# A change to a kernel

A Trainium2 kernel in Tile. Each change is traced through the code before it is run; then its result is given, and at the end why.

## The inputs

From the reference program:

~~~python
D_MODEL = 1024
BATCH = 1
SEQ = 256
DEPTH = 1
CHUNK = 64
D_MIX = D_MODEL
N_GROUPS = 4
GROUP_W = D_MIX // N_GROUPS
HEAD_DIM = 64
FOX_HEADS = GROUP_W // HEAD_DIM
FOX_DH = HEAD_DIM
Q_BLOCK = 128
FOX_BIAS_INIT = 2.0
GDN_HEADS = GROUP_W // HEAD_DIM
GDN_DK = HEAD_DIM
GDN_DV = HEAD_DIM
GDN_CONV = 4
HG_HEADS = GROUP_W // HEAD_DIM
HG_DK = HEAD_DIM
HG_DV = HEAD_DIM
HG_KW = HG_HEADS * HG_DK
GLA_HEADS = GROUP_W // HEAD_DIM
GLA_DV = HEAD_DIM
GLA_DK = HEAD_DIM // 2
GLA_KW = GLA_HEADS * GLA_DK
GLA_RANK = 16
GLA_NORM = 16.0
LA_BLOCK = 16
D_FF = ((8 * D_MODEL // 3 + 255) // 256) * 256
FFN_CONV = 3
EPS = 1e-6
IN_SIZES = (
    3 * GROUP_W, FOX_HEADS,
    3 * GROUP_W, GDN_HEADS, GDN_HEADS, GROUP_W,
    HG_KW, HG_KW, GROUP_W, GROUP_W,
    2 * GLA_KW, GROUP_W, GLA_RANK, GROUP_W,
)
IN_COLS = sum(IN_SIZES)
DEPTH_2 = 2
N_A_LAYERS = DEPTH_2 // 2
N_B_LAYERS = DEPTH_2 - N_A_LAYERS
CONV_WIDTH = 3
N_HEADS = 8
HEAD_DIM_2 = D_MODEL // (2 * N_HEADS)
def setup_inputs(seed=0):
    out = dict(first_inputs(seed))
    for name, value in second_inputs(seed + 1).items():
        if name != "x":
            out[name + "_2"] = value
    return out
def setup_inputs(seed=0):
    import zlib
    import numpy as np
    out = dict(_drawn_inputs(seed))
    spreads = {}
    factors = {'fox_b_f': 67.952, 'gla_b_gk': 3.324, 'ffn_conv_b': 2.87, 'g_pre_ple_2': 4.64}
    for name, (base, spread) in spreads.items():
        noise = np.random.default_rng([zlib.crc32(name.encode()), seed]).standard_normal(out[name].shape)
        drawn = base * np.exp(spread * noise) if base else spread * noise
        out[name] = jnp.asarray(drawn.astype(out[name].dtype))
    for name, factor in factors.items():
        out[name] = (out[name] * factor).astype(out[name].dtype)
    return out
~~~

## The kernel

This version passes the check below. Parts that the changes do not touch are left out, as marked.

~~~python
import math
from contextlib import ExitStack
import numpy as np
import concourse.bass as bass
import concourse.tile as tile
from concourse import mybir
F32 = mybir.dt.float32
F32R = mybir.dt.float32r
I32 = mybir.dt.int32
AF = mybir.ActivationFunctionType
ALU = mybir.AluOpType
PSUM = bass.MemoryType.PSUM
P = 128
T = 256
# ... lines 15 to 20 left out
UW = 1024
# ... lines 22 to 24 left out
def in_col_tiles():
    o = {}
    off = 0
    for name, n in (("fq", 256), ("fk", 256), ("fv", 256), ("ff", 4), ("dq", 256), ("dk", 256),
                    ("dv", 256), ("db", 4), ("da", 4), ("dz", 256), ("hq", 256), ("hf", 256),
                    ("hi", 256), ("hg", 256), ("lq", 128), ("lk", 128), ("lv", 256), ("lgk", 16),
# ... lines 31 to 41 left out
PAR, NPAR = _layout([
# ... lines 43 to 46 left out
    ("fqn", 1), ("fkn", 1), ("fon", 1), ("don", 1), ("hon", 1), ("lon", 1),
# ... lines 48 to 51 left out
CON, NCON = _layout([
    ("ident", 128), ("bones", 128), ("fmask", 256), ("umask", 128),
# ... lines 54 to 57 left out
def build_consts():
# ... lines 59 to 66 left out
    put("ident", np.eye(P))
# ... lines 68 to 75 left out
    for n in (128, 32, 8):
        put(f"rs{n}", np.broadcast_to((t % n != 0)[None, :], (P, T)))
# ... lines 78 to 110 left out
class Stream:
# ... lines 112 to 122 left out
    def emit_unit(self):
        nc, u = self.nc, self.emitted
        while len(self.raws) <= u:
# ... lines 126 to 128 left out
        hi = self.hip.tile([P, UW], F32R, name=f"whi{u}", tag="whi")
        lo = self.lop.tile([P, UW], F32R, name=f"wlo{u}", tag="wlo")
        for a in range(0, valid, UW // 2):
            b = min(valid, a + UW // 2)
            nc.scalar.copy(hi[:, a:b], r[:, a:b])
        nc.vector.tensor_tensor(out=lo[:, :valid], in0=r[:, :valid], in1=hi[:, :valid].bitcast(F32),
                                op=ALU.subtract)
        self.units[u] = (hi, lo)
        self.emitted += 1
    def block(self, name, k, m, n=1):
        pos = len(self.order)
        u, o = divmod(pos * P, UW)
        while self.emitted < min(self.nu, u + self.ahead + 1):
# ... lines 142 to 145 left out
        hi, lo = self.units[u]
        return hi[:, o:o + P * n], lo[:, o:o + P * n]
class Net:
    def __init__(self, ctx, tc, xin, wst, par, con, con2, pin, lam, out, dbg=None):
# ... lines 150 to 162 left out
        self.con_t = cp.tile([P, NCON], F32, name="con")
# ... lines 164 to 175 left out
        nc.gpsimd.dma_start(self.con_t, con)
# ... lines 177 to 187 left out
    def con(self, name, i=0, n=None):
        o, w = CON[name]
        n = w if n is None else n
        return self.con_t[:, o + i:o + i + n]
# ... lines 192 to 197 left out
    def act(self, out, in_, func, **k):
        b = k.get("bias", 0.0)
        if isinstance(b, (int, float)) and b != 0.0:
            k["bias"] = self.bias(b)[:in_.shape[0]] if in_.shape[0] != P else self.bias(b)
        return self.nc.scalar.activation(out=out, in_=in_, func=func, **k)
    def tt(self, out, a, b, op):
        return self.nc.vector.tensor_tensor(out=out, in0=a, in1=b, op=op)
# ... lines 205 to 210 left out
    def mm(self, out, lhsT, rhs, start=True, stop=True):
        return self.nc.tensor.matmul(out, lhsT, rhs, start=start, stop=stop)
    def bank(self, tag, shape=(P, 2, T)):
        self.bank_i += 1
        return self.pp.tile(list(shape), F32, name=f"{tag}{self.bank_i}", tag=tag)
# ... lines 216 to 220 left out
    def mark(self, name):
        self.last = name
        if self.dbg is not None and "marks" in self.dbg:
            self.dbg["marks"].append((self.nc.next_id(), name))
# ... lines 225 to 229 left out
        if self.dbg is not None and name in self.dbg:
# ... lines 231 to 236 left out
    def gemm(self, name, banks, groups, xh, xl, kouter, K=KD, k0=0, klast=None):
        self.mark('gemm '+name)
        klast = K - 1 if klast is None else klast
        if kouter:
            for k in range(K):
                for ps, g in zip(banks, groups):
                    for j, m in enumerate(g):
                        self.mm3(ps[:, j], self.st.block(name, k, m), xh[:, k], xl[:, k],
                                 k == 0 and j == 0, k == K - 1 and j == len(g) - 1)
        else:
            for ps, g in zip(banks, groups):
                for j, m in enumerate(g):
                    for k in range(K):
                        self.mm3(ps[:, j], self.st.block(name, k, m), xh[:, k], xl[:, k], k == 0, k == K - 1)
    def gemm_tok(self, name, ps, m, xh, xl):
        self.mark('gemm_tok '+name)
        for k in range(KD):
            self.gemm_tok_k(name, ps, m, xh, xl, k)
    def gemm_tok_k(self, name, ps, m, xh, xl, k):
        wh, wl = self.st.block(name, k, m, 2)
        for b in range(2):
            c = slice(b * P, b * P + P)
            o = ps[:, b]
# ... lines 260 to 262 left out
    def split(self, hi, lo, src):
        self.nc.scalar.copy(hi, src)
        self.tt(lo, src, hi.bitcast(F32), ALU.subtract)
    def split_gain(self, gname, xh=None, xl=None):
        self.mark('split_gain ')
        xh = self.xh if xh is None else xh
        xl = self.xl if xl is None else xl
        for k in range(KD):
            self.split_gain_k(gname, k, xh, xl)
    def split_gain_k(self, gname, k, xh, xl):
        g = self.par(gname, k)
        self.act(xh[:, k], self.x[:, k], AF.Identity, scale=g)
        self.stt(xl[:, k], self.x[:, k], g, xh[:, k].bitcast(F32), ALU.mult, ALU.subtract)
    def rstd(self, rp, name, tp=None, tag="sq", tag0=None):
        self.mark('rstd ')
        nc = self.nc
        tp = rp if tp is None else tp
        kw = {} if tp is not rp else {"bufs": 2}
        acc = tp.tile([P, 2, T], F32, name=f"sacc_{name}", tag="sacc" if tp is rp else tag, **({} if tp is not rp else {"bufs": 1}))
        for j in range(4):
            if j == 0:
                self.act(acc, self.x[:, 0:2], AF.Square)
            else:
                sq = tp.tile([P, 2, T], F32, name=f"sq_{name}{j}", tag=tag, **kw)
                self.act(sq, self.x[:, 2 * j:2 * j + 2], AF.Square)
                self.tt(acc, acc, sq, ALU.add)
        a1 = tp.tile([P, T], F32, name=f"sa_{name}", tag=tag, **kw)
        self.tt(a1, acc[:, 0], acc[:, 1], ALU.add)
        ss = self.ring() if tag0 is None else self.bank(tag0)
        self.mm(ss[:, 0], self.ones, a1)
        return self.rsqrt(rp, ss[:, 0], [P, T], 1.0 / D, name)
    def rsqrt(self, rp, src, shape, scale, name, tag="rs", bufs=1, mul=None):
        r = rp.tile(shape, F32, name=f"r_{name}", tag=tag, bufs=bufs)
        self.act(r, src, AF.Ln, scale=scale, bias=EPS)
        self.act(r, r, AF.Exp, scale=-0.5)
        return r
    def two(self, r, n=2):
        return r.rearrange("p (a t) -> p a t", a=1).to_broadcast([P, n, T])
    def silu_inplace(self, tp, x, shape, name, tag):
        e = tp.tile(shape, F32, name=f"e_{name}", tag=tag)
        self.act(e, x, AF.Exp, scale=-1.0)
        self.ts(e, e, 1.0e18, ALU.min, 1.0, ALU.add)
        self.act(e, e, AF.Ln)
        self.act(e, e, AF.Exp, scale=-1.0)
        self.tt(x, x, e, ALU.mult)
    def mixers(self):
        tc = self.tc
        with ExitStack() as es:
            pool = lambda name, bufs: es.enter_context(tc.tile_pool(name=name, bufs=bufs))
            self.mx = pool("mx", 1)
            self.gp = pool("gp", 2)
            self.hp = pool("hp", 3)
            self.mh, self.ml = self.xh, self.xl
            self.in_proj()
            acc = self.bankacc()
            self.gemm_korder("w_out", acc, self.mh, self.ml, (0, 1, 4, 5, 6, 7, 2, 3))
            return acc
    def gemm_korder(self, name, acc, xh, xl, ks):
        self.mark("korder " + name)
        for i, k in enumerate(ks):
            for m in range(8):
                self.mm3(acc[m // 2][:, m % 2], self.st.block(name, k, m), xh[:, k], xl[:, k],
                         i == 0 and m % 2 == 0, i == len(ks) - 1 and m % 2 == 1)
# ... lines 326 to 332 stand in the diff
        for k in range(KD):
            self.split_gain_k("norm1", k, xh, xl)
# ... lines 335 to 345 stand in the diff
        nc.vector.tensor_copy(rcol, rc[:, 0:2])
        mq = mx.tile([P, 2, T], F32, name="mq")
        self.tt(mq[:, 0], bs[0][:, 0], rs, ALU.mult)
        self.stt(mq[:, 1], bs[0][:, 1], 32.0 ** -0.5, rs, ALU.mult, ALU.mult)
        self.misc(mq[:, 0])
        uu = [self.gdn_u(bs[i], nm) for i, nm in ((1, "k"), (2, "q"), (3, "v"))]
        threads = {"g": self.gdn(*uu)}
        res = {}
        def fm_step(nm, cols=(0, 1), scale=None, dst=None):
            b = self.bank("A")
            self.gemm(nm, [b], [cols], xh, xl, False)
            self.mark("evac " + nm)
            d = mx.tile([P, len(cols), T], F32, name=f"s_{nm}") if dst is None else dst
            self.tt(d, b[:, 0:len(cols)], self.two(rs, len(cols)), ALU.mult)
            res[nm] = d
        def tok_step(nm):
            b = self.bank("A")
            self.gemm_tok(nm, b, 0, xh, xl)
            v = self.x[:, 6:8] if nm == "fv" else mx.tile([P, 2, T], F32, name=f"v_{nm}")
            for j in range(2):
                self.act(v[:, j], b[:, j], AF.Copy, scale=rcol[:, j:j + 1])
# ... lines 367 to 388 stand in the diff
            self.zg[kt] = res[nm]
        for nm, kt in (("hg", 4), ("lg", 6), ("dz", 2)):
            steps.append(lambda nm=nm, kt=kt: gate(nm, kt))
        lab = {}
        rate = {"g": 6, "h": 6, "f": 5}
        def advance():
            for key in list(threads):
                for _ in range(rate[key]):
                    try:
                        if key in lab:
                            self.mark(lab[key])
                        next(threads[key])
                        lab[key] = self.last
                    except StopIteration:
                        del threads[key]
                        break
        for st in steps:
            st()
            advance()
        while threads:
            advance()
        for kt in (4, 6, 2):
            self.finish(kt)
        nc.sync.dma_start(self.x, self.xin)
    def finish(self, kt, gated=True):
        self.mark(f"finish{kt}")
        o = self.on[kt]
        if gated:
            self.tt(o, o, self.zg[kt], ALU.mult)
        self.split(self.mh[:, kt:kt + 2], self.ml[:, kt:kt + 2], o)
    def headnorm(self, bank, gname, kt, tp):
        self.mark("headnorm " + gname)
        gp = self.gp
        sq = gp.tile([P, 2, T], F32, name=f"hn{kt}", tag="t" + tp)
        self.act(sq, bank, AF.Square)
        yield
        ms = self.bank(tp)
        self.mm(ms, self.con("bones"), sq)
# ... lines 427 to 433 stand in the diff
        self.on[kt] = o
        yield
    def misc(self, m):
        self.mark("misc ")
        mx, gp = self.mx, self.gp
        w = gp.tile([P, T], F32, name="mw", tag="t1", bufs=2)
        self.ts(w, m, self.par("mbias"), ALU.add, self.con("sgn"), ALU.mult)
        a = gp.tile([P, T], F32, name="ma", tag="t1", bufs=2)
        self.act(a, w, AF.Abs)
        self.act(a, a, AF.Exp, scale=-1.0)
        self.act(a, a, AF.Ln, bias=1.0)
        self.stt(a, w, 0.0, a, ALU.max, ALU.add)
        sc = mx.tile([P, 1], F32, name="msc")
        self.act(sc, self.par("alog"), AF.Exp)
        self.ts(sc, sc, -1.0, ALU.mult)
        self.ts(a, a, sc, ALU.mult)
# ... lines 450 to 457 stand in the diff
        self.tt(u[:, :, 3:], bank, self.rsb, ALU.mult)
        return u
    def gdn_conv(self, u, t0, nm):
        self.mark("gdn_conv " + nm)
        v = self.gp.tile([P, 2, T], F32, name=f"dc{nm}", tag=f"dc{nm}", bufs=1)
        w = lambda h, j: self.par("dconv", 4 * (t0 + h) + j)
        for h in range(2):
            self.act(v[:, h], u[:, h, 3:], AF.Copy, scale=w(h, 3))
        for j in (2, 1, 0):
            for h in range(2):
                self.stt(v[:, h], u[:, h, j:j + T], w(h, j), v[:, h], ALU.mult, ALU.add)
        yield
        self.silu_inplace(self.gp, v, [P, 2, T], f"dc{nm}", "tg")
        yield
        return v
    def l2(self, x, name):
        gp = self.gp
        sq = gp.tile([P, 2, T], F32, name=f"l2{name}", tag="tg")
        self.act(sq, x, AF.Square)
        ms = self.bank("g")
        self.mm(ms, self.con("bones"), sq)
        yield
        r = self.rsqrt(gp, ms, [P, 2, T], 1.0, f"l2{name}", tag="tg", bufs=2)
        yield
        return r
    def gdn(self, uk, uq, uv):
        nc, mx, gp = self.nc, self.mx, self.gp
# ... lines 485 to 493 stand in the diff
        kq = mx.tile([P, 2, 2, T], F32, name="kq", tag="X4", bufs=2)
        rk = yield from self.l2(k, "k")
        self.tt(k, k, rk, ALU.mult)
        bb = self.bank("g")
        for t in range(2):
# ... lines 499 to 506 stand in the diff
        Dm = mx.tile([P, 4, 2, P], F32, name="Dm", tag="X4", bufs=2)
        eg = gp.tile([P, 4, P], F32, name="eg", tag="dcq", bufs=1)
        wc = mx.tile([P, 4], F32, name="wc")
        for hp in range(2):
            gb = self.bank("g")
            for j in range(2):
                self.mm(gb[:, j], self.con("sel", (2 * hp + j) * P, P)[0:4], self.C[0:4])
            for j in range(2):
                h = 2 * hp + j
                for b in range(2):
                    self.stt(Dm[:, h, b], gb[:, j, b * P:b * P + P], ng[:, b, h:h + 1], self.con("umask"),
                             ALU.add, ALU.min)
            self.act(Dm[:, 2 * hp:2 * hp + 2], Dm[:, 2 * hp:2 * hp + 2], AF.Exp)
            self.act(eg[:, 2 * hp:2 * hp + 2], gb[:, :, P:], AF.Exp)
            self.tt(wc[:, 2 * hp:2 * hp + 2], gb[:, :, P - 1], ng[:, 0, 2 * hp:2 * hp + 2], ALU.add)
            yield
        self.act(wc, wc, AF.Exp)
# ... lines 524 to 547 left out
        Nc = mx.tile([P, 2, 4, 32], F32, name="Nc")
        for b in range(2):
            for g in range(4):
                s = slice(32 * g, 32 * g + 32)
                nc.any.tensor_copy(Nc[s, b], UK[s, :, 2 * P * b + 32 * g:2 * P * b + 32 * g + 32])
        yield
        self.mark("gdn inv")
        V = {}
        def bmat(b, l):
            B = gp.tile([P, 4, 32], F32, name=f"Bm{b}{l}", tag=f"Bm{b}", bufs=2)
            msk = self.con("gm", 32 * l, 32).rearrange("p (a r) -> p a r", a=1).to_broadcast([P, 4, 32])
            self.tt(B, Nc[:, b], msk, ALU.mult)
            return B
        idm = self.con("i32").rearrange("p (a r) -> p a r", a=1).to_broadcast([P, 4, 32])
# ... lines 562 to 568 stand in the diff
                Bl[b] = bmat(b, l)
                L[b] = gp.tile([P, 4, 32], F32, name=f"L{b}{l}", tag=f"L{b}", bufs=1)
                nc.vector.transpose(out=L[b].rearrange("p a r -> p (a r)"), in_=V[b].rearrange("p a r -> p (a r)"))
            yield
            for b in range(2):
                pw = self.bank("g", (P, 4, 32))
                for h in range(4):
                    for g in range(4):
                        s = slice(32 * g, 32 * g + 32)
                        self.mm(pw[s, h], Bl[b][s, h], L[b][s, h])
                W[b] = gp.tile([P, 4, 32], F32, name=f"W{b}{l}", tag=f"W{b}", bufs=1)
                nc.scalar.copy(W[b], pw)
            yield
            for b in range(2):
                pv = self.bank("g", (P, 4, 32))
                for h in range(4):
                    for g in range(4):
                        s = slice(32 * g, 32 * g + 32)
                        self.mm(pv[s, h], W[b][s, h], V[b][s, h])
                vn = gp.tile([P, 4, 32], F32, name=f"V{b}{l}", tag=f"V{b}", bufs=2)
                self.tt(vn, V[b], pv, ALU.subtract)
                V[b] = vn
# ... lines 591 to 605 stand in the diff
        for b in range(2):
            if b == 1:
                px = self.bank("g", (P, 4, 64))
                for h in range(4):
                    self.mm(px[:, h], UK[:, h, P:2 * P], X[:, 0, h])
                self.tt(R[:, 1], R[:, 1], px, ALU.subtract)
                yield
            for i in range(4):
                s = slice(32 * i, 32 * i + 32)
                if i > 0:
                    pr = self.bank("g", (P, 4, 64))
                    for h in range(4):
                        self.mm(pr[s, h], UK[0:32 * i, h, 2 * P * b + 32 * i:2 * P * b + 32 * i + 32], X[0:32 * i, b, h])
                    self.tt(R[s, b], R[s, b], pr[s], ALU.subtract)
                px = self.bank("g", (P, 4, 64))
                for h in range(4):
                    self.mm(px[s, h], V[b][s, h], R[s, b, h])
                nc.scalar.copy(X[s, b], px[s])
                yield
                if b == 0:
                    qk_part(i)
                    yield
        ob = self.bank("g")
        for h in range(4):
            o = ob[64 * (h % 2):64 * (h % 2) + 64, h // 2]
            self.mm(o, X[:, 0, h], UQ[:, h, 0:2 * P], True, False)
            self.mm(o[:, P:], X[:, 1, h], UQ[:, h, 2 * P:], False, True)
# ... lines 633 to 644 stand in the diff
        head = (lambda e, j: 2 * j + e) if wide else (lambda e, j: 2 * e + j)
        hsl = (lambda e: slice(e, None, 2)) if wide else (lambda e: slice(2 * e, 2 * e + 2))
        AT = mx.tile([P, 4, 3 * P], F32, name=f"AT{pre}", tag="AT", bufs=4)
        nc.gpsimd.memset(AT, 0.0)
        acc = mx.tile([P, 2, 4, 32], F32, name=f"acc{pre}", tag="lacc", bufs=2)
        lows, mids = [], []
# ... lines 651 to 657 stand in the diff
            for e in range(2):
                pp = slice(64 * e, 64 * e + 64)
                for j in range(2):
# ... lines 661 to 667 stand in the diff
                    for b in range(2):
                        for g in range(4):
                            c = slice(b * P + 32 * g, b * P + 32 * g + 32)
                            self.mm(lows[e][32 * g:32 * g + 32, lv % 3, j, b], lhs[pp, j if wide else 0, c],
                                    rhs[pp, j, c])
        def low_take(l0):
            for j in range(l0, l0 + 3):
                msk = self.con("hm", 32 * j, 32)
                for e in range(2):
                    src = lows[e][:, j % 3].rearrange("p t b r -> p (t b) r")
                    if j == 0:
                        self.tt(acc[:, e], src, bc(msk, 4), ALU.mult)
                    else:
                        nc.vector.copy_predicated(acc[:, e], bc(msk.bitcast(I32), 4), src)
        for i, h in enumerate((128, 64, 32, 16, 8, 4, 2, 1)):
            if h in (128, 32, 8):
# ... lines 684 to 690 stand in the diff
                self.act(wf[:, :, 0], wf[:, :, 0], AF.Exp)
                self.act(wf[:, :, 1], gf[:, :, 1], AF.Exp)
            else:
                gff = g.rearrange("p t (n c) -> p (t n) c", c=2 * h)
                self.tt(W.rearrange("p t (n c) -> p (t n) c", c=2 * h), gff,
                        gff[:, :, h - 1:h].to_broadcast([P, nb, 2 * h]), ALU.subtract)
                self.act(wf[:, :, 0], wf[:, :, 0], AF.Exp, scale=-1.0)
                self.act(wf[:, :, 1], wf[:, :, 1], AF.Exp)
            yield
            if wide:
# ... lines 701 to 718 stand in the diff
            elif h == 32:
                for b in range(2):
                    for g2 in (0, 2):
                        c = b * P + 32 * g2
                        pairs(lambda e, j, l, r: self.mm(mids[e][32 * g2:32 * g2 + 32, j, b, 64:96], l, r), W, Wr,
                              slice(c, c + 32), slice(c + 32, c + 64))
                at4 = AT.rearrange("p h (b c) -> p h b c", c=P)
                for e in range(2):
                    nc.scalar.copy(at4[0:64, hsl(e), 0::2, 64:P], mids[e][0:64, :, :, 0:64])
                    for g2 in (0, 2):
                        s = slice(32 * g2, 32 * g2 + 32)
                        nc.any.tensor_copy(at4[s, hsl(e), 0::2, 32 * g2 + 32:32 * g2 + 64], mids[e][s, :, :, 64:96])
            else:
                lv = {16: 0, 8: 1, 4: 2, 2: 3, 1: 4}[h]
                low_mm(lv, W, Wr)
                if lv == 2:
                    yield
                    low_take(0)
            yield
        low_mm(5, k, q)
        yield
        low_take(3)
        yield
        order = "p (t e) r -> p e t r" if wide else "p (e t) r -> p e t r"
        for g in range(4):
            s = slice(32 * g, 32 * g + 32)
            for b in range(2):
                nc.any.tensor_copy(
# ... lines 747 to 759 stand in the diff
        lbp = self.par("hlb", 0, 2)
        lb = mx.tile([P, 2], F32, name="lb")
        sm = mx.tile([P, 2], F32, name="lbs")
        om = mx.tile([P, 2], F32, name="lbo")
        lo = mx.tile([P, 2], F32, name="lbl")
        self.tt(lb, lbp, lbp, ALU.subtract)
        self.act(lb, lb, AF.Exp)
        nc.vector.reciprocal(sm, lb)
        self.tt(sm, sm, lb, ALU.mult)
        self.tt(lb, sm, sm, ALU.subtract)
        self.ts(om, lb, -1.0, ALU.mult, 1.0, ALU.add)
        self.act(lo, om, AF.Ln)
        sh = [P, 2, T]
        e = gp.tile(sh, F32, name="hfe", tag="th")
        self.act(e, u, AF.Abs)
        self.act(e, e, AF.Exp, scale=-1.0)
        self.act(e, e, AF.Ln, bias=1.0)
        yield
        ls = mx.tile(sh, F32, name="hls")
        self.stt(ls, u, 0.0, e, ALU.min, ALU.subtract)
        self.tt(u, ls, u, ALU.subtract)
        yield
        for t in range(2):
            self.act(u[:, t], u[:, t], AF.Exp, bias=lo[:, t:t + 1])
        r = gp.tile(sh, F32, name="hfr", tag="th")
        self.ts(r, ls, -43.0, ALU.max)
        self.act(r, r, AF.Exp, scale=-1.0)
        for t in range(2):
            self.act(r[:, t], r[:, t], AF.Ln, scale=lb[:, t:t + 1], bias=om[:, t:t + 1])
        yield
        self.tt(ls, ls, r, ALU.add)
        q0 = gp.tile(sh, F32, name="hq0", tag="th")
        self.act(q0, q, AF.Exp, scale=-1.0)
        self.ts(q0, q0, 1.0e18, ALU.min, 1.0, ALU.add)
        self.act(q0, q0, AF.Ln)
# ... lines 795 to 805 stand in the diff
        yield
        e = gp.tile([P, T], F32, name="le", tag="t1", bufs=2)
        self.act(e, u, AF.Abs)
        self.act(e, e, AF.Exp, scale=-1.0)
        self.act(e, e, AF.Ln, bias=1.0)
        a = mx.tile([P, 1, T], F32, name="lla")
        self.stt(a[:, 0], u, 0.0, e, ALU.min, ALU.subtract)
        self.ts(a[:, 0], a[:, 0], 1.0 / 16.0, ALU.mult)
        yield
# ... lines 815 to 823 stand in the diff
        gq = mx.tile([P, 1], F32, name="fgq")
        self.ts(gq, self.par("fqn"), 0.125, ALU.mult)
        for x, g, nm in ((q, gq, "q"), (k, self.par("fkn"), "k")):
            sq = gp.tile([P, 2, T], F32, name=f"fx{nm}", tag="tf")
            self.act(sq, x, AF.Square)
            ms = self.bank("f")
            self.mm(ms, self.con("bones"), sq)
            yield
            r = self.rsqrt(gp, ms, [P, 2, T], 1.0 / 64, f"fx{nm}", tag="tf", bufs=2)
            self.stt(x, x, g, r, ALU.mult, ALU.mult)
            yield
        mxs = mx.tile([P, 4, 2], F32, name="fmx")
        sm = mx.tile([P, 4, 2], F32, name="fsm")
        PT = mx.tile([P, 4, 3 * P], F32, name="fPT", tag="AT", bufs=4)
        Pms = {}
        def soft(h):
            t, p0 = h // 2, 64 * (h % 2)
            pp = slice(p0, p0 + 64)
            ps = self.bank("f", (P, 3 * P))
            sel = self.con("sel", h * P, P)[64:128] if h % 2 else self.con("self", t * P, P)[0:64]
            cr = self.C[64:128] if h % 2 else self.C[0:64]
            self.mm(ps[:, P:], q[pp, t, P:], k[pp, t], True, False)
            self.mm(ps[:, P:], sel, cr, False, True)
            self.mm(ps[:, 0:P], q[pp, t, 0:P], k[pp, t, 0:P], True, False)
            self.mm(ps[:, 0:P], sel, cr[:, 0:P], False, True)
            yield
            Pm = Pms[h] = gp.tile([P, 3 * P], F32, name=f"fP{h}", tag="fP", bufs=2)
            for i, (c, msk) in enumerate(((slice(0, P), self.con("fmask", P, P)), (slice(P, 3 * P), self.con("fmask")))):
                dst = Pm[:, c]
                nc.vector.tensor_tensor_reduce(out=dst, in0=ps[:, c], in1=msk, scale=-1.0, scalar=3.0e38, op0=ALU.add,
                                               op1=ALU.min, accum_out=mxs[:, h, i:i + 1])
                self.act(dst, dst, AF.Exp, scale=-1.0, bias=mxs[:, h, i:i + 1], accum_out=sm[:, h, i:i + 1])
# ... lines 856 to 860 left out
        def turn(h):
            pt = self.bank("f", (P, 3, P))
            for j in range(3):
                nc.tensor.transpose(pt[:, j], Pms[h][:, j * P:j * P + P], self.con("ident"))
            nc.any.tensor_copy(PT[:, h], pt.rearrange("p a b -> p (a b)"))
        for h in range(4):
            yield from soft(h)
            turn(h)
            yield
        ob = self.bank("f")
        for h in range(4):
            o = ob[64 * (h % 2):64 * (h % 2) + 64, h // 2]
# ... lines 873 to 875 left out
        yield from self.headnorm(ob, "fon", 0, "f")
    def add_plain(self, acc, gname):
        self.mark('add_plain ')
        for j in range(4):
            self.tt(self.x[:, 2 * j:2 * j + 2], self.x[:, 2 * j:2 * j + 2], acc[j], ALU.add)
            for k in (2 * j, 2 * j + 1):
                self.split_gain_k(gname, k, self.xh, self.xl)
    def add_normed(self, rp, parts, gpost, gpres, name, filler=None, final=False):
        self.mark("add_normed " + name)
# ... lines 885 to 894 left out
        self.mark("add_normed2 " + name)
# ... lines 896 to 909 left out
    def ffn(self, name, cname, taps, bias, mid=None):
        self.mark('ffn '+name)
        nc, tc = self.nc, self.tc
        acc = None
        with ExitStack() as es:
            wk = es.enter_context(tc.tile_pool(name=f"wk_{name}", bufs=2))
# ... lines 916 to 920 left out
            def up_mm(i):
                self.mark(f"{name}_up{i}")
                ps = self.ring()
                for h in range(2):
                    for k in range(KD):
                        self.mm3(ps[:, h], self.st.block(name + "_up", k, h * NFF + i), self.xh[:, k],
                                 self.xl[:, k], k == 0, k == KD - 1)
                return ps
            def up_post(i, ps):
                self.mark(f"{name}_post{i}")
                u = U[i % 3]
                self.tt(u[:, :, 2:], ps, st["rsb"], ALU.mult)
# ... lines 933 to 951 left out
            def down(i):
                self.mark(f"{name}_down{i}")
# ... lines 954 to 957 left out
            st["rsb"] = self.two(self.rstd(wk, name))
            self.mark("ffn " + name)
            banks = [self.ring() for _ in range(NK)]
# ... lines 961 to 979 left out
    def shortconv(self):
        self.mark('shortconv ')
        nc, tc = self.nc, self.tc
        with ExitStack() as es:
            wk = es.enter_context(tc.tile_pool(name="wk_sc", bufs=2))
# ... lines 985 to 990 left out
            r = self.rstd(wk, "sc")
# ... lines 992 to 994 left out
            self.mark("shortconv")
            banks = [self.ring() for _ in range(3)]
            def post(j, b):
                gc, uu, gb = b
                p = wk.tile([P, 2, T], F32, name=f"scp{j}", tag="scp")
                self.tt(p, gc, st["r2"], ALU.mult)
# ... lines 1001 to 1009 left out
                self.tt(v, v, gb, ALU.mult)
# ... lines 1011 to 1027 left out
            for j in range(1, 4):
                b = []
                for c in (1, 2, 0):
                    ps = self.ring()
                    self.gemm("w_sc_in", [ps], [(8 * c + 2 * j, 8 * c + 2 * j + 1)], self.xh, self.xl, False)
                    b.append(ps)
# ... lines 1034 to 1037 left out
    def ple_proj(self, i, half):
        ph, pl = self.ph[i]
        banks = [self.ring() for _ in range(2)]
        g = [(4 * half, 4 * half + 1), (4 * half + 2, 4 * half + 3)]
        self.gemm(f"ple_proj{i}", banks, g, ph, pl, False, K=2)
        for b, (m, _) in zip(banks, g):
            self.nc.scalar.copy(self.pr[i][:, m:m + 2], b)
# ... lines 1045 to 1053 left out
    def ple(self, i, wk):
        pr = self.pr[i]
        y = []
        rs = self.rstd(wk, f"ple{i}")
        banks = [self.ring() for _ in range(2)]
        self.gemm(f"ple_gate{i}", banks, [(0, 1), (2, 3)], self.xh, self.xl, True)
        def post(k, n, ps):
            g = wk.tile([P, n, T], F32, name=f"pg{i}{k}", bufs=1)
            self.tt(g, ps[:, 0:n], self.two(rs, n), ALU.mult)
# ... lines 1063 to 1069 left out
        for m in ((4, 5), (6,), (7,)):
            ps = self.ring()
            self.gemm(f"ple_gate{i}", [ps], [m], self.xh, self.xl, False)
            post(m[0], len(m), ps)
        return y
    def bias_setup(self, bp, part):
# ... lines 1076 to 1078 left out
        self.mark("bias_anti")
# ... lines 1080 to 1084 left out
    def bias_tables(self, bp, tp):
        self.mark('bias_tables ')
        nc = self.nc
        ps = self.ring((P, 512))
# ... lines 1089 to 1091 left out
        self.mm(ps[0:8, 0:384], self.par("relb", 0, 8)[0:32], con2("onehot")[0:32])
        t = tp.tile([P, 384], F32, name="btab")
        self.tt(t[0:8], ps[0:8, 0:384], con2("brow")[0:8], ALU.add)
# ... lines 1095 to 1102 left out
        nc.scalar.dma_start(lam, self.lam_in.rearrange("(a b) c -> a b c", a=1).to_broadcast([P, 4, 64]))
# ... lines 1104 to 1107 left out
        self.act(s, s, AF.Exp)
# ... lines 1109 to 1113 left out
    def diff_attn(self, kvh, kvl):
        nc, tc = self.nc, self.tc
        with ExitStack() as es:
            wk = es.enter_context(tc.tile_pool(name="wk_da", bufs=2))
            vt = wk.tile([P, 2, 8, P], F32, name="vt", bufs=1)
# ... lines 1119 to 1122 left out
            def evac_qk(hp, pk, pq):
                for nm, ps, r in (("k", pk, "r"), ("q", pq, "r8")):
                    t = wk.tile([P, 2, T], F32, name=f"{nm}t{hp}", tag=nm + "t")
                    self.tt(t, ps, self.two(st[r]), ALU.mult)
                    for j in range(2):
                        qk[nm, 2 * hp + j] = t[:, j]
            def v_evac(c, ps):
                for b in range(2):
                    self.act(vt[:, b, 2 * c:2 * c + 2].rearrange("p a b -> p (a b)"), ps[:, b], AF.Copy,
                             scale=st["rcol"][:, b:b + 1])
                st["v"].add(c)
            def attn(h):
                q, k = qk["q", h], qk["k", h]
                self.mark(f"attn{h}")
                tag = "gh"[h % 2]
                sb = [self.bank(tag, (P, 3 * P)) for _ in range(2)]
# ... lines 1139 to 1147 left out
                for qb, cc, bias in cs:
                    for m in range(2):
# ... lines 1150 to 1152 left out
                        self.act(dst, dst, AF.Exp, scale=-1.0, bias=mx[:, qb, m:m + 1],
# ... lines 1154 to 1158 left out
                for qb, c, _ in cs:
# ... lines 1160 to 1163 left out
                for j in range(3):
                    nc.tensor.transpose(pt[:, j], at[:, j * P:j * P + P], self.con("ident"))
                aT = wk.tile([P, 3, P], F32, name=f"daT{h}", tag="daT")
                nc.scalar.copy(aT, pt)
                yield
                while h // 2 not in st["v"]:
                    yield
                po = self.bank("f", (P, 2, T))
                self.mm(po[:, 0], vt[:, 0, h], aT[:, 0:2].rearrange("p a b -> p (a b)"), True, False)
                self.mm(po[:, 0, P:], vt[:, 1, h], aT[:, 2], False, True)
# ... lines 1174 to 1184 left out
            r = self.rstd(wk, "da")
# ... lines 1186 to 1188 left out
            rc = self.ring((P, 512))
            for b in range(2):
                self.mm(rc[:, b:b + 1], r[:, b * P:b * P + P], self.con("ident", 0, 1))
            rcol = wk.tile([P, 2], F32, name="rcol2", bufs=1)
            nc.vector.tensor_copy(rcol, rc[:, 0:2])
            st["rcol"] = rcol
            self.mark("da_kouter")
# ... lines 1196 to 1205 left out
            threads = [attn(h) for h in range(2)]
            lab = {}
            def advance(n):
                for t in list(threads):
                    for _ in range(n):
                        try:
                            if id(t) in lab:
                                self.mark(lab[id(t)])
                            next(t)
                            lab[id(t)] = self.last
                        except StopIteration:
                            threads.remove(t)
                            break
            def v_step(c):
                self.mark(f"da_v{c}")
                ps = self.bank("A")
                self.gemm_tok("w_kv", ps, 8 + 2 * c, kvh, kvl)
                v_evac(c, ps)
            for hp in range(1, 4):
                self.mark(f"da_qk{hp}")
                pk, pq = self.bank("A"), self.bank("A")
                self.gemm("w_kv", [pk], [(2 * hp, 2 * hp + 1)], kvh, kvl, False)
                advance(3)
                self.mark(f"da_qk{hp}")
                self.gemm("w_q", [pq], [(2 * hp, 2 * hp + 1)], self.xh, self.xl, False)
                evac_qk(hp, pk, pq)
                advance(3)
                threads.append(attn(2 * hp))
                threads.append(attn(2 * hp + 1))
                v_step(hp)
                advance(3)
            while threads:
                advance(1)
            self.acc_tags, self.ring_tags = "AAgg", "hf"
# ... lines 1240 to 1242 left out
    def run(self):
# ... lines 1244 to 1270 left out
        for i in range(2):
            with ExitStack() as es:
                wk = es.enter_context(tc.tile_pool(name=f"wk_ple{i}", bufs=1))
# ... lines 1274 to 1292 left out
def pack_params(I):
# ... lines 1294 to 1305 left out
    for n, s in (("fqn", "fox_qn_g"), ("fkn", "fox_kn_g"), ("fon", "fox_on_g"), ("don", "gdn_on_g"),
                 ("hon", "hg_on_g"), ("lon", "gla_on_g")):
# ... lines 1308 to 1351 left out
    per = CW // P
# ... lines 1353 to 1355 left out
def build(nc, dbg_names=(), marks=None):
    def dram(name, shape, kind="ExternalInput"):
        return nc.dram_tensor(name, list(shape), F32, kind=kind).ap()
    args = [dram("xin", (P, KD, T)), dram("wst", (NCHUNK, P, CW)), dram("par", (P, NPAR)),
            dram("con", (P, NCON)), dram("con2", (P, NCON2)), dram("pin", (2, P, 2, T)), dram("lam", (4, 64)),
# ... lines 1361 to 1369 left out
def host_arrays(I, order):
    con, con2 = build_consts()
    return {"xin": fm(I["x"][0]), "wst": pack_weights(I, order), "par": pack_params(I), "con": con, "con2": con2,
            "pin": np.stack([fm(I["p_2"][i, 0]) for i in range(2)]),
            "lam": np.ascontiguousarray(I["diff_lambda_2"][0])}
def kernel(**inputs):
    import concourse.bacc as bacc
    from concourse.bass_utils import run_bass_kernel_spmd
    I = {k: np.asarray(v) for k, v in inputs.items()}
# ... lines 1379 to 1383 left out
~~~

## The check

Each version is built for the chip and then run in the instruction-level simulator with its race detector on. The run must end, and the outputs must be finite and agree with the reference within bounds. A version can fail by a data race, a semaphore race, a deadlock, NaN or inf, wrong values, a read of memory that it has not written, or a refusal by the build. The simulator fills memory that was never written with NaN and refuses most reads of bytes that still belong to an earlier tile. Tile gives a tile its slot at its first write; tiles of one tag take their slots in the order in which the code first writes them, while other ready work may be reordered; a deadlock over slots is found when the kernel is built.

## Change 1, to the kernel above

~~~diff
--- before.py
+++ after.py
@@ -326,7 +326,7 @@
     def in_proj(self):
         nc = self.nc
         xh, xl, mx, gp = self.xh, self.xl, self.mx, self.gp
-        bs = [self.bank(t) for t in "ffAA"]
+        bs = [self.bank(t) for t in "AAgh"]
         names = [("misc", 0), ("lq", 0), ("dk", 0), ("dk", 1), ("dq", 0), ("dq", 1), ("dv", 0), ("dv", 1)]
         self.mark("proj0")
         self.st.ahead = 0
@@ -335,11 +335,13 @@
             for j, (nm, m) in enumerate(names):
                 self.mm3(bs[j // 2][:, j % 2], self.st.block(nm, k, m), xh[:, k], xl[:, k],
                          k == 0 and j % 2 == 0, k == KD - 1 and j % 2 == 1)
+            if k == 5:
+                rs = self.rstd(mx, "n1", gp, "tg", "f")
+                self.mark("proj0")
         self.st.ahead = 3
-        rs = self.rstd(mx, "n1", gp, "tg", "g")
         rsb = self.two(rs)
         self.rs, self.rsb = rs, rsb
-        rc = self.bank("h", (P, 512))
+        rc = self.bank("f", (P, 512))
         for b in range(2):
             self.mm(rc[:, b:b + 1], rs[:, b * P:b * P + P], self.con("ident", 0, 1))
         rcol = mx.tile([P, 2], F32, name="rcol")
@@ -367,22 +369,22 @@
             res[nm] = v
         def start(which):
             if which == "h":
-                def hg():
-                    yield from self.hgrn(res["hf"], res["hq"], res["hi"])
+                threads["h"] = self.hgrn(res["hf"], res["hq"], res["hi"])
+            else:
+                def lf():
                     yield from self.gla(mq, res)
-                threads["h"] = hg()
-            else:
-                def fox():
+                    while "fv" not in res:
+                        yield
                     yield from self.fox(res["fq"], res["fk"], res["fv"])
                     self.finish(0, False)
                     yield
-                threads["f"] = fox()
-        fqk = mx.tile([P, 2, 2, T], F32, name="fqk", tag="X4", bufs=2)
+                threads["f"] = lf()
+        fqk = mx.tile([P, 2, 2, T], F32, name="fqk")
         self.zg = {}
-        steps = [lambda: fm_step("hf"), lambda: fm_step("hq"), lambda: tok_step("hi"), lambda: start("h"),
+        steps = [lambda: fm_step("lk", (0,)), lambda: tok_step("lv"), lambda: start("f"),
+                 lambda: fm_step("hf"), lambda: fm_step("hq"), lambda: tok_step("hi"), lambda: start("h"),
                  lambda: fm_step("fq", dst=fqk[:, 0]), lambda: fm_step("fk", dst=fqk[:, 1]),
-                 lambda: tok_step("fv"), lambda: start("f"),
-                 lambda: fm_step("lk", (0,)), lambda: tok_step("lv")]
+                 lambda: tok_step("fv")]
         def gate(nm, kt):
             fm_step(nm, dst=self.x[:, kt - 2:kt])
             self.silu_inplace(self.gp, res[nm], [P, 2, T], f"z{nm}", "tf")
@@ -427,7 +429,7 @@
         yield
         r = self.rsqrt(gp, ms, [P, 2, T], 1.0 / 64, f"hn{kt}", tag="t" + tp, bufs=2)
         yield
-        o = self.mx.tile([P, 2, T], F32, name=f"on{kt}", tag="on", bufs=4)
+        o = self.mx.tile([P, 2, T], F32, name=f"on{kt}", tag="on", bufs=3)
         self.stt(o, bank, self.par(gname), r, ALU.mult, ALU.mult)
         if not hasattr(self, "on"):
             self.on = {}
@@ -450,8 +452,8 @@
         self.C = mx.tile([P, T], F32, name="mC")
         self.nc.vector.tensor_tensor_scan(out=self.C, data0=self.con("rstm"), data1=a, initial=0.0,
                                           op0=ALU.mult, op1=ALU.add)
-        self.beta = mx.tile([P, T], F32, name="mbeta")
-        self.act(self.beta[32:36], a[32:36], AF.Exp)
+        self.act(self.C[32:36], a[32:36], AF.Exp)
+        self.beta = self.C
     def gdn_u(self, bank, nm):
         u = self.gp.tile([P, 2, T + 3], F32, name=f"du{nm}", tag="du", bufs=3)
         self.nc.gpsimd.memset(u[:, :, 0:3], 0.0)
@@ -485,9 +487,13 @@
         k = yield from self.gdn_conv(uk, 2, "k")
         self.mark("gdn a")
         gc = self.bank("g", (P, 512))
+        gb = self.bank("g", (P, 512))
         for b in range(2):
             self.mm(gc[:, 4 * b:4 * b + 4], self.C[0:4, b * P:b * P + P], self.con("ident", 0, 4)[0:4])
+            self.mm(gb[:, 4 * b:4 * b + 4], self.beta[32:36, b * P:b * P + P], self.con("ident", 32, 4)[32:36])
         ng = mx.tile([P, 2, 4], F32, name="ng")
+        bcol = mx.tile([P, 8], F32, name="bcol")
+        nc.vector.tensor_copy(bcol, gb[:, 0:8])
         self.ts(ng, gc[:, 0:8].rearrange("p (b h) -> p b h", b=2), -1.0, ALU.mult)
         q = yield from self.gdn_conv(uq, 0, "q")
         self.mark("gdn b")
@@ -499,8 +505,6 @@
             self.mm(bb[:, t], self.con("selb", t * P, P)[32:36], self.beta[32:36])
         self.tt(kq[:, :, 0], k, bb, ALU.mult)
         yield
-        bs = gp.tile([P, 2, T], F32, name="bs", tag="tg")
-        nc.scalar.copy(bs, bb)
         rq = yield from self.l2(q, "q")
         self.stt(kq[:, :, 1], q, 0.125, rq, ALU.mult, ALU.mult)
         self.mark("gdn c")
@@ -562,7 +566,6 @@
         for b in range(2):
             V[b] = gp.tile([P, 4, 32], F32, name=f"V{b}0", tag=f"V{b}", bufs=2)
             self.tt(V[b], idm, bmat(b, 0), ALU.subtract)
-        R = mx.tile([P, 2, 4, 64], F32, name="dR")
         for l in range(1, 5):
             L, Bl, W = {}, {}, {}
             for b in range(2):
@@ -591,15 +594,15 @@
             yield
             if l == 1:
                 v = yield from self.gdn_conv(uv, 4, "v")
-                self.tt(v, v, bs, ALU.mult)
-                yield
             elif l == 2:
+                R = gp.tile([P, 2, 4, 64], F32, name="dR", tag="du", bufs=3)
                 vt = self.bank("g", (P, 2, 4, 64))
                 for b in range(2):
                     for t in range(2):
                         nc.tensor.transpose(vt[:, b, 2 * t:2 * t + 2].rearrange("p h e -> p (h e)"),
                                             v[:, t, b * P:b * P + P], self.con("ident"))
-                nc.scalar.copy(R, vt)
+                self.tt(R.rearrange("p b h e -> p (b h) e"), vt.rearrange("p b h e -> p (b h) e"),
+                        bcol.rearrange("p (a c) -> p a c", c=1).to_broadcast([P, 8, 64]), ALU.mult)
                 yield
         self.mark("gdn solve")
         X = gp.tile([P, 2, 4, 64], F32, name="dX", tag="dcv", bufs=1)
@@ -633,12 +636,12 @@
         yield
         yield from self.headnorm(ob, "don", 2, "g")
     def scan(self, a, n2, pre, n):
-        g = self.hp.tile([P, n2, T], F32, name=f"G{pre}{n}", tag="G", bufs=2)
+        g = self.hp.tile([P, n2, T], F32, name=f"G{pre}{n}", tag="G" + pre, bufs=2)
         for t in range(n2):
             self.nc.vector.tensor_tensor_scan(out=g[:, t], data0=self.con(f"rs{n}"), data1=a[:, t],
                                               initial=0.0, op0=ALU.mult, op1=ALU.add)
         return g
-    def linattn(self, q, k, a, v, n2, pre, gname, kt):
+    def linattn(self, q, k, a, v, n2, pre, gname, kt, tg):
         self.mark("linattn " + pre)
         nc, mx, hp = self.nc, self.mx, self.hp
         wide = n2 == 2
@@ -651,7 +654,7 @@
         bc = lambda m, n: m.rearrange("p (a r) -> p a r", a=1).to_broadcast([P, n, 32])
         flat = lambda x, h: x.rearrange("p t (n c h) -> p (t n) c h", c=2, h=h)
         if not wide:
-            wj = [mx.tile([P, 2, T], F32, name=f"wj{i}") for i in range(2)]
+            wj = [mx.tile([P, 2, T], F32, name="wj")]
             for w in wj:
                 nc.gpsimd.memset(w, 0.0)
         def pairs(out, lhs, rhs, lsl, rsl):
@@ -661,7 +664,7 @@
                     out(e, j, lhs[pp, j if wide else 0, lsl], rhs[pp, j, rsl])
         def low_mm(lv, lhs, rhs):
             if lv % 3 == 0:
-                lows[:] = [self.bank("h", (P, 3, 2, 2, 32)) for _ in range(2)]
+                lows[:] = [self.bank(tg, (P, 3, 2, 2, 32)) for _ in range(2)]
             for e in range(2):
                 pp = slice(64 * e, 64 * e + 64)
                 for j in range(2):
@@ -684,7 +687,7 @@
                 g = self.scan(a, n2, pre, h)
             gf = flat(g, h)
             nb = gf.shape[1]
-            W = hp.tile([P, n2, T], F32, name=f"W{pre}{h}", tag="he", bufs=3)
+            W = hp.tile([P, n2, T], F32, name=f"W{pre}{h}", tag="he" + pre, bufs=3)
             wf = flat(W, h)
             if h in (128, 32, 8):
                 self.tt(wf[:, :, 0], gf[:, :, 0, h - 1:h].to_broadcast([P, nb, h]), gf[:, :, 0], ALU.subtract)
@@ -701,18 +704,18 @@
                 self.tt(wf[:, :, 1], wf[:, :, 1], flat(q, h)[:, :, 1], ALU.mult)
                 Wr = W
             else:
-                Wr = wj[i % 2]
+                Wr = wj[0]
                 for j in range(2):
                     self.tt(flat(Wr[:, j:j + 1], h)[:, :, 1], wf[:, :, 1], flat(q[:, j:j + 1], h)[:, :, 1], ALU.mult)
             self.tt(wf[:, :, 0], wf[:, :, 0], flat(k, h)[:, :, 0], ALU.mult)
             yield
             if h == 128:
-                ps = [self.bank("h", (P, 2, P)) for _ in range(2)]
+                ps = [self.bank(tg, (P, 2, P)) for _ in range(2)]
                 pairs(lambda e, j, l, r: self.mm(ps[e][:, j], l, r), W, Wr, slice(0, P), slice(P, T))
                 for e in range(2):
                     nc.scalar.copy(AT[:, hsl(e), P:2 * P], ps[e])
             elif h == 64:
-                mids = [self.bank("h", (P, 2, 2, 96)) for _ in range(2)]
+                mids = [self.bank(tg, (P, 2, 2, 96)) for _ in range(2)]
                 for b in range(2):
                     pairs(lambda e, j, l, r: self.mm(mids[e][0:64, j, b, 0:64], l, r), W, Wr,
                           slice(b * P, b * P + 64), slice(b * P + 64, b * P + P))
@@ -747,13 +750,13 @@
                     AT[s, :, 2 * P * b + 32 * g:2 * P * b + 32 * g + 32].rearrange(order, e=2),
                     acc[s].rearrange("p e (t b) r -> p e t b r", b=2)[:, :, :, b])
         yield
-        ob = self.bank("h")
+        ob = self.bank(tg)
         for h in range(4):
             o = ob[64 * (h % 2):64 * (h % 2) + 64, h // 2]
             self.mm(o, v[:, 0, 64 * h:64 * h + 64], AT[:, h, 0:2 * P], True, False)
             self.mm(o[:, P:], v[:, 1, 64 * h:64 * h + 64], AT[:, h, 2 * P:], False, True)
         yield
-        yield from self.headnorm(ob, gname, kt, "h")
+        yield from self.headnorm(ob, gname, kt, tg)
     def hgrn(self, u, q, v):
         self.mark("hgrn ")
         nc, mx, hp, gp = self.nc, self.mx, self.hp, self.gp
@@ -795,11 +798,11 @@
         self.act(q0, q0, AF.Exp, scale=-1.0)
         yield
         self.stt(q, q, 0.125, q0, ALU.mult, ALU.mult)
-        yield from self.linattn(q, u, ls, v, 2, "h", "hon", 4)
+        yield from self.linattn(q, u, ls, v, 2, "h", "hon", 4, "h")
     def gla(self, mq, res):
         self.mark("gla ")
         mx, gp = self.mx, self.gp
-        pg = self.bank("h", (P, T))
+        pg = self.bank("f", (P, T))
         self.mm(pg, self.par("wgk", 0, P)[96:112], mq[96:112, 0])
         u = gp.tile([P, T], F32, name="lu", tag="t1", bufs=2)
         self.act(u, pg, AF.Identity, bias=self.par("bgk"))
@@ -815,9 +818,7 @@
         qq = mx.tile([P, 2, T], F32, name="lqq")
         for j in range(2):
             self.act(qq[:, j], mq[:, 1], AF.Copy, scale=self.con("hsel", j, 1))
-        while "lv" not in res:
-            yield
-        yield from self.linattn(qq, res["lk"], a, res["lv"], 1, "l", "lon", 6)
+        yield from self.linattn(qq, res["lk"], a, res["lv"], 1, "l", "lon", 6, "f")
     def fox(self, q, k, v):
         self.mark("fox ")
         nc, mx, gp = self.nc, self.mx, self.gp
~~~

### Trace

1. Hunks in order.
- `bs` tags "ffAA" become "AAgh" (PSUM).
- `rstd` moves inside the k loop at `k == 5`, bank tag "f"; `rc` moves from "h" to "f".
- `start`: thread "h" runs `hgrn` alone; thread "f" runs `gla`, then `fox`, then `finish(0, False)`. `fqk` leaves tag "X4" for its own slot. The step order changes.
- Tag "on": `bufs` 4 becomes 3.
- `beta` is written into `self.C[32:36]`.
- New bank `gb` (tag "g") and new tile `bcol` [P, 8].
- `bs` of `gdn` is removed; `R` moves from `mx` to `gp` tag "du", scaled by `bcol`.
- `scan` tag becomes "G"+pre; `W` tag becomes "he"+pre.
- `wj` shrinks to one tile.
- `linattn` takes its bank tag `tg`: "h" for hgrn, "f" for gla.

2. PSUM in `in_proj`. The line `tag = "gh"[h % 2]; sb = [self.bank(tag, ...) for _ in range(2)]`, and "AAgg" as accumulator tags, imply two slots for each of four tags, eight banks. The pool line is left out. `bs` holds A, A, g, h. `ss` and `rc` take both "f" slots. `ss` is freed after `rsqrt` and `rc` after the copy to `rcol`. The `rstd` matmul at k = 5 writes its own bank, so its start flag clears no bits of `bs`. It depends only on `self.x`, which nothing overwrites yet.

3. Do `gc` and `gb` starve tag "g"? `bs[2]` (dq) holds one "g" slot until `gdn_u` reads it. That read is emitted before the thread starts and needs only `rs`. `gc` is read by `self.ts(ng, ...)` and `gb` by `tensor_copy(bcol, gb[:, 0:8])`, both at once. The `gb` matmul has lhsT [4, 128] at partitions 32:36 and rhs `ident[32:36, 32:36]`, giving a [128, 4] output: beta by token. Both operands start at partition 32, a legal row tile. `gc` uses row tile 0 in a different bank, so the row-tile collision is avoided. Columns 0:8 are all written before the copy.

4. `bcol` layout. Column 4b+h holds beta of head h for token block b. `R` is viewed as "p (b h) e", index 4b+h, broadcast over e = 64. That equals the old scaling of `v` by `bs` before the transpose. The op has one PSUM tensor input, `vt`, on VectorE, which is legal.

5. Does `C[32:36]` overwrite data someone needs? The scan writes all of `C`, then ScalarE rewrites rows 32:36, ordered by Tile as write after write. `gdn` reads `C[0:4]`. `fox` reads `self.C[0:64]` through `self.con("self", t * P, P)[0:64]`. Rows 32:36 now hold exp(a), finite values. Whether the selector is zero on those rows is decided in `build_consts`, left out. No finding rests on it.

6. `R` in tag "du" (3 slots). uk, uq, uv fill them. `R` is first written at l == 2, after uk and uq were read in their convolutions and uv at l == 1. A slot is 2·259·4 = 2072 bytes, and `R` needs 2·4·64·4 = 2048, so it fits and gets a freed slot.

7. One `wj`. Each level writes only the odd half-blocks `[:, :, 1]`, and the matmuls read `Wr` before the next level's write. Stale halves from earlier levels were also present with two tiles: level i+2 reused the tile. The last trip `low_mm(5, k, q)` does not use `Wr`. The stale entries are finite, and the `hm` masks of `low_take` select by level. Tile orders the write after the reads.

8. Tag "on" with three slots. Four tiles exist: on6 (gla), on4 (hgrn), on2 (gdn), on0 (fox). Readers are:
- on0: `self.finish(0, False)`, right after `fox`.
- on4, on6, on2: `for kt in (4, 6, 2): self.finish(kt)`, after every thread ends.
The question is whether the fourth tile written can get a slot.

9. Write order by yields. Each step is followed by one `advance`: g 6, h 6, f 5. Thread f starts at step 3.
- `gla` has 2 yields, plus `linattn` 8·3 + 1 + 5 and headnorm 4, about 36. on6 is written near advance 3 + 7 = 10.
- `fox` waits for "fv" (step 10), then about 4 + 4·3 + 4, roughly 20 to 24 yields. on0 comes near advance 15.
- hgrn starts at step 7 with about 38 yields, so on4 comes near advance 13.
- `gdn` has about 2+1+2+1+2+2+2 + 1 + 15 + 13 + 4 plus unseen yields in lines 524 to 547, roughly 48 to 55. At 6 per advance from step 1, on2 comes near advance 8 to 10.
So on0 is the fourth write, with on2, on6 and on4 holding the slots.

10. Does that form a cycle? on0's write needs one release, that is `finish` of 4, 6 or 2. `finish(4)` does `self.tt(o, o, self.zg[4], ...)` and splits into `mh[:, 4:6]`, where `self.mh, self.ml = self.xh, self.xl`. It depends on zg[4] (step 11) and on all gemm reads of `xh`, ending at step 13. None of these depends on on0. Its instructions come later in program order than the on0 write, but Tile may reorder ready work: first writes of one tag keep order, and `finish` allocates no tile. `finish(4)` can run, free on4, and on0 proceeds. The gate silu uses tag "tf", shared with fox's `sq` and `r`. Those at steps 11 to 13 are written before fox's headnorm tiles (advance about 15), so they do not wait behind `r` of hn0. No cycle through "on".

11. `finish(0, False)` writes `xh[:, 0:2]`. If emitted before the "dz" gemm at step 13, that gemm would read overwritten input and give wrong values. By step 9, fox begins no earlier than advance 10, after gla's 36 yields. Advances 10 to 13 give at most 20 yields, and gla's tail takes most of advance 10. Printed fox yields: 4 in the norms, 2 per head (8), 4 in headnorm, 16 in total, plus any in left-out lines. Thread f's total is 36 + 16 = 52, above the 55 calls? Advances 3 to 12 precede step 13: 50 calls. The finish is on call 53 or later, so it falls after the "dz" gemm. Recount of gla: 2 + (8·3 + 1 = 25; each level has yields after Exp, after the k product, at the end) + 4 after the loop (`low_mm(5)`, `low_take(3)`, copies, `ob`) + headnorm 4 = 35. Total 51, finish on call 52, still above 50. Step 9's estimate for on0 is corrected to advance 13 or 14, near on4. Either may be fourth. In advance 13, h runs before f. If hn0's "tf" tiles follow the dz silu, step 10 stands, since `st()` precedes `advance()`.

12. Tag "AT" has 4 slots for ATl, ATh, PT and unseen gdn tiles. gla and hgrn now overlap, but ATl is released at gla's `ob`, before PT. "lacc" with 2 slots holds both. "tf" serves hn6 and fox in sequence.

13. SBUF growth per partition. Added: `fqk` 4096, "Gl" 2048, "hel" 3072, `bcol` 32. Removed: one "on" 2048, `beta` 1024, `dR` 2048, one `wj` 2048. Net about +2 KiB. The total cannot be formed from the printed lines.

14. Weight order is recorded by `block` calls and follows the new step order.

15. Weighing. No fault is certain. Possible faults rank as SBUF overflow from +2 KiB, then a slot deadlock on "on", then wrong values from an early `finish(0)` or the `C` rows. The riskiest access is the write of `xh[:, 0:2]`, closed by the yield count placing it after `gate("dz", 2)`. The forecast is a pass.

Verdict before the run: it passes the check (chance of passing: 62 in 100).

### Result

The version passed the check.

## Why change 1 passed

A near version failed with a data race:

~~~text
PsumBankConflict: PSUM bank conflict (core 0): PE WRITE(g8_489) and the earlier PE WRITE(g8_489) both use PSUM bank 3, partitions 0-31, and nothing orders them: the earlier instruction is PE instruction #227 and engine PE is only synchronized with PE instructions through #218. PSUM collision: two Tensor Engine matmuls from different row tiles (stationary operands at SBUF partitions 0 and 32, tiling mode 32x128) write the same PSUM bank quadrant (partitions 0-127 and 0-127) without ordering. The PE array runs different row tiles of one tiling mode concurrently; on trn2 this is NRT error 1004 (PSUM_COLLISION) at 4 or more fp32 columns per matmul and silently wrong sums at 1-2 columns.
[cut]
~~~

From that version to this one:

~~~diff
--- before.py
+++ after.py
@@ -488,10 +488,11 @@
         self.mark("gdn a")
         gc = self.bank("g", (P, 512))
+        gb = self.bank("g", (P, 512))
         for b in range(2):
             self.mm(gc[:, 4 * b:4 * b + 4], self.C[0:4, b * P:b * P + P], self.con("ident", 0, 4)[0:4])
-            self.mm(gc[:, 8 + 4 * b:12 + 4 * b], self.beta[32:36, b * P:b * P + P], self.con("ident", 32, 4)[32:36])
+            self.mm(gb[:, 4 * b:4 * b + 4], self.beta[32:36, b * P:b * P + P], self.con("ident", 32, 4)[32:36])
         ng = mx.tile([P, 2, 4], F32, name="ng")
         bcol = mx.tile([P, 8], F32, name="bcol")
-        nc.vector.tensor_copy(bcol, gc[:, 8:16])
+        nc.vector.tensor_copy(bcol, gb[:, 0:8])
         self.ts(ng, gc[:, 0:8].rearrange("p (b h) -> p b h", b=2), -1.0, ALU.mult)
         q = yield from self.gdn_conv(uq, 0, "q")
~~~

The sharpest risk is the new beta transpose in `gdn`. Two matmuls are issued back to back: one with its stationary operand `self.C[0:4, ...]` at partition 0, the other with `self.beta[32:36, ...]` at partition 32. These are two row tiles, and both outputs span partitions 0-127. The Trainium skill ("PSUM — Partial Sum Buffer") states that different row tiles may not access one bank at the same time and that software must keep them apart; disjoint columns are not offered as an exception. The message states the same rule.

The near version wrote the second product into `gc[:, 8 + 4 * b:12 + 4 * b]`, the same tile as `gc[:, 4 * b:4 * b + 4]`. Its message names two PE writes to `g8_489` in bank 3, with "stationary operands at SBUF partitions 0 and 32", which matches this pair. Each matmul writes 4 fp32 columns, the size at which the message gives error 1004.

The line `gb = self.bank("g", (P, 512))` closes it: a [P, 512] fp32 tile is 2 KiB per partition, a whole bank, and `gc` and `gb` are live together, so the row tiles write different banks. The kernel before the change had only the partition-0 matmul into `gc`. The chip: not run.

The trace in hindsight. Step 3 decided it: separate banks for the two row tiles.

- Step 9: gla "about 36" is 35; fox's "4·3" is 2 printed yields per head. Step 11 corrected both.
- Step 11: "finish on call 52" is right on the printed yields. gla's 35 yields fill advances 3 to 9, so fox's 16 fit calls 36 to 51 and 52 holds only if "fv" is ready at advance 10, which it is; the margin over 50 is two calls. "gla's tail takes most of advance 10" is false, since no call of advance 10 ends in gla.
- Step 11: "h runs before f" is false. `start("f")` is step 3 and `start("h")` step 7, and `advance` walks `threads` in insertion order, so f runs first. hgrn has 37 yields, not about 38. On the printed yields on0 is written on f's call 51 and on4 on h's call 37, both in advance 13, so on4 is the fourth write and `finish(0, False)` is issued before it.
- Step 10: on the printed yields, fox's headnorm tiles do not come at about advance 15. On the printed yields hn0's `sq` and `r` come on calls 48 and 50, in advance 12, before the "dz" silu, so the condition in step 11 is not met unless left-out lines of `soft` or `fox` yield.

Steps 2 and 5 rested on left-out lines; step 10 on a guess about reordering. The pass settles, in the build, space and the "on" slots, and, in the simulator, the `C[32:36]` rows and the place of `finish(0, False)`.

To carry over. When a change adds a matmul whose stationary operand starts at a different 32-partition row tile than a neighbouring matmul of the same tiling mode, check that the two outputs lie in different PSUM banks or different 32-partition quadrants, or that a wait or an explicit drain orders them; separate columns of one bank quadrant do not keep them apart.
